# A change to a kernel

A Trainium2 kernel in Tile. Each change is traced through the code before it is run; then its result is given, and at the end why.

## The inputs

From the reference program:

~~~python
D_MODEL = 1024
BATCH = 1
SEQ = 1024
DEPTH = 1
DEC_BATCH = 1
DEC_SEQ = 1024
PAST_LEN = 128
HEAD_DIM = 64
A_HEADS = 8
A_KV = 2
B_HEADS = 8
B_KV = 2
A_WIDTH = A_HEADS * HEAD_DIM
B_WIDTH = B_HEADS * HEAD_DIM
WINDOW = 128
BLOCK = 128
N_META = 16
GRID_W = 64
ROPE_THETA = 10000.0
LN_EPS = 1e-5
RMS_EPS = 1e-6
NEG_INF = -1e30
ALPHA = (2.0 * DEPTH) ** 0.25
BETA = (8.0 * DEPTH) ** -0.25
IN_SPLITS = (A_HEADS * HEAD_DIM, A_KV * HEAD_DIM, A_KV * HEAD_DIM, A_WIDTH,
             B_HEADS * HEAD_DIM, B_KV * HEAD_DIM, B_KV * HEAD_DIM, B_WIDTH,
             D_MODEL, D_MODEL)
D_IN = sum(IN_SPLITS)
kernel_name = "hybrid_window_axial_gqa_encoder"
_drawn_inputs = setup_inputs
def setup_inputs(seed: int = 0) -> dict:
    key = jax.random.key(seed)
    ks = jax.random.split(key, 13)
    f32 = jnp.float32
    return {
        "x_prompt": jax.random.normal(ks[0], (BATCH, SEQ, D_MODEL), f32),
        "x_sample": jax.random.normal(ks[1], (DEC_BATCH, DEC_SEQ, D_MODEL), f32),
        "meta_tokens": jax.random.normal(ks[2], (N_META, D_MODEL), f32),
        "w_in": jax.random.normal(ks[3], (DEPTH, D_MODEL, D_IN), f32) * D_MODEL ** -0.5,
        "attn_a_sink": jax.random.normal(ks[4], (DEPTH, A_HEADS), f32) * 0.5,
        "q_norm_b": 1.0 + 0.02 * jax.random.normal(ks[5], (DEPTH, HEAD_DIM), f32),
        "k_norm_b": 1.0 + 0.02 * jax.random.normal(ks[6], (DEPTH, HEAD_DIM), f32),
        "w_branch_a": jax.random.normal(ks[7], (DEPTH, A_WIDTH, D_MODEL), f32) * (A_WIDTH ** -0.5 * BETA),
        "w_branch_b": jax.random.normal(ks[8], (DEPTH, B_WIDTH, D_MODEL), f32) * (B_WIDTH ** -0.5 * BETA),
        "w_out": jax.random.normal(ks[9], (DEPTH, D_MODEL, D_MODEL), f32) * (D_MODEL ** -0.5 * BETA),
        "ln_gain": 1.0 + 0.02 * jax.random.normal(ks[10], (DEPTH, D_MODEL), f32),
        "ln_bias": 0.02 * jax.random.normal(ks[11], (DEPTH, D_MODEL), f32),
    }
def setup_inputs(seed=0):
    import zlib
    import numpy as np
    out = dict(_drawn_inputs(seed))
    spreads = {}
    factors = {'meta_tokens': 8.0,
     'w_in': 4.794,
     'attn_a_sink': 8.0,
     'q_norm_b': 8.0,
     'k_norm_b': 8.0,
     'w_branch_a': 5.43,
     'w_branch_b': 8.0,
     'w_out': 4.8,
     'ln_gain': 2.919,
     'ln_bias': 2.83}
    for name, (base, spread) in spreads.items():
        noise = np.random.default_rng([zlib.crc32(name.encode()), seed]).standard_normal(out[name].shape)
        drawn = base * np.exp(spread * noise) if base else spread * noise
        out[name] = __import__('jax').numpy.asarray(drawn.astype(out[name].dtype))
    for name, factor in factors.items():
        out[name] = (out[name] * factor).astype(out[name].dtype)
    return out
~~~

## The kernel

This version passes the check below.

~~~python
from contextlib import ExitStack
import heapq
import math
import re
from types import SimpleNamespace
import numpy as np
import concourse.bass as bass
from concourse import mybir
from concourse._compat import with_exitstack
F32 = mybir.dt.float32
F32R = mybir.dt.float32r
BF16 = mybir.dt.bfloat16
I32 = mybir.dt.int32
AF = mybir.ActivationFunctionType
ALU = mybir.AluOpType
AX = mybir.AxisListType
PSUM = bass.MemoryType.PSUM
DRAM = bass.MemoryType.DRAM
P = 128
D = 1024
S = 1024
NT = S // P
KT = D // P
HD = 64
NH = 8
NKV = 2
G = 4
NM = 16
CK = 512
NC = S // CK
CT = CK // P
XF = 3
WF, WF1 = 3, 8
GSPLIT = 1
XSUB = (False, True)
DELAY = {
    "pe": {"pe": 0.0, "act": 0.2, "dve": 0.2, "pool": 0.22, "dma": 0.2},
    "act": {"pe": 0.28, "act": 0.13, "dve": 0.15, "pool": 0.18, "dma": 0.18},
    "dve": {"pe": 0.26, "act": 0.13, "dve": 0.13, "pool": 0.16, "dma": 0.15},
    "pool": {"pe": 0.15, "act": 0.08, "dve": 0.09, "pool": 0.1, "dma": 0.15},
}
TABLES = {AF.Exp: "exp", AF.Tanh: "exp", AF.Sigmoid: "sigmoid"}
TABLE_LOAD = 1.28
DMA_ISSUE, DMA_START, DMA_DONE = 0.475, 1.1, 0.9
PB = (4, 3, 3)
OFF = (3, 3)
ROPE_TAGS = (("rq1", 1), ("rq2", 1), ("rqo", 2))
EARLY = (3.7, 10.0)
LEAD = 4.55
WSUB = (0, 1, 1, 1)
BOOST = {"rotate": 12, "silu": 12, ("fillq", 0): 2.3, ("fillz", 0): 0.4, ("max", 0): 1.8, ("maxima", 0): 1.8, ("shift", 1): -1.2,
         ("scores", 0): 1.3, ("split_p", 1): -0.6, ("values", 0): -4.9, ("scale_z", 0): 4.1}
POOL_SPLITS = ()
ALPHA = 2.0 ** 0.25
SCALE = HD ** -0.5
NEG = -1e30
COL = {"qa": 0, "ka": 512, "za": 768, "qb": 1280, "kb": 1792, "zb": 2048, "ga": 2560, "gb": 3584}
def constants():
    def table(pos, dim):
        inv = (np.float32(10000.0) ** (-np.arange(0, dim, 2, dtype=np.float32) / np.float32(dim))).astype(np.float32)
        ang = pos.astype(np.float32)[:, None] * inv[None]
        return np.cos(ang), np.sin(ang)
    def ta(pos):
        c, s = table(pos, 64)
        return np.stack([np.concatenate([c, c], 1), np.concatenate([-s, s], 1)], 1)
    def tb(row, col):
        cr, sr = table(row, 32)
        cc, sc = table(col, 32)
        return np.stack([np.concatenate([cr, cr, cc, cc], 1), np.concatenate([-sr, sr, -sc, sc], 1)], 1)
    tok = np.arange(S)
    meta = np.arange(NM)
    tiles = lambda t: np.ascontiguousarray(t.reshape(NT, P, 2, HD).transpose(1, 0, 2, 3)).astype(np.float32)
    c = {}
    c["rope_a"] = tiles(ta(tok + NM))
    c["rope_b"] = tiles(tb(tok // 64, tok % 64))
    c["rope_ma"] = ta(meta).astype(np.float32)
    c["rope_mb"] = tb(meta - NM, meta - NM).astype(np.float32)
    m = np.zeros((P, 400), np.float32)
    q = np.arange(P)[:, None]
    k = np.arange(P)[None, :]
    m[:, 0:128] = np.where(k >= q, 0.0, NEG)
    m[:, 256:384] = np.where(k <= q, 0.0, NEG)
    c["mask"] = m
    c["delta"] = -np.eye(NH, dtype=np.float32)
    o = np.zeros((10, NKV, CK), np.float32)
    o[:8] = 1.0
    c["ones"] = o
    c["ident"] = np.eye(P, dtype=np.float32)
    return c
class View:
    def __init__(self, buf, shape, dims, box, steps=()):
        self.buf, self.shape, self.dims, self.box, self.steps = buf, tuple(shape), dims, box, steps
    def _with(self, shape, dims, box, *step):
        return View(self.buf, shape, dims, box, self.steps + (step,))
    def __getitem__(self, idx):
        full = idx if isinstance(idx, tuple) else (idx,)
        full += (slice(None),) * (len(self.shape) - len(full))
        shape, dims, box = [], [], list(self.box)
        for i, n, r in zip(full, self.shape, self.dims):
            one = not isinstance(i, slice)
            l, h, _ = (i, i + 1, 1) if one else i.indices(n)
            if r is not None:
                box[r] = (box[r][0] + l, box[r][0] + h)
            if not one:
                shape.append(h - l)
                dims.append(r)
        return self._with(shape, dims, box, "__getitem__", (idx,), {})
    def rearrange(self, pattern, **sizes):
        left, right = (re.findall(r"\([^)]*\)|\S+", side) for side in pattern.split("->"))
        size, dim = dict(sizes), {}
        for group, n, r in zip(left, self.shape, self.dims):
            names = group.strip("()").split()
            known = [size[k] for k in names if k in size]
            for k in names:
                size.setdefault(k, n // math.prod(known))
                dim[k] = r if len(names) == 1 else None
        groups = [g.strip("()").split() for g in right]
        return self._with([math.prod(size[k] for k in g) for g in groups],
                          [dim[g[0]] if len(g) == 1 else None for g in groups], self.box, "rearrange", (pattern,), sizes)
    def bitcast(self, dtype):
        return self._with(self.shape, self.dims, self.box, "bitcast", (dtype,), {})
    def unsqueeze(self, i):
        put = lambda t, v: (*t[:i], v, *t[i:])
        return self._with(put(self.shape, 1), put(self.dims, None), self.box, "unsqueeze", (i,), {})
    def to_broadcast(self, shape):
        return self._with(shape, [None] * len(shape), self.box, "to_broadcast", (shape,), {})
    def real(self):
        ap = self.buf.real
        for name, a, k in self.steps:
            ap = getattr(ap, name)(*a, **k)
        return ap
class Buf:
    def __init__(self, make, space):
        self.make, self.space, self.real, self.uses, self.before, self.ring = make, space, None, [], (), None
        self.over, self.tag = False, None
class Op:
    def __init__(self, eng, name, a, k, cost, views):
        self.eng, self.name, self.a, self.k, self.cost, self.views = eng, name, a, k, cost, views
        self.deps, self.end, self.left, self.next, self.ready = {}, None, 0, [], 0.0
class Engine:
    def __init__(self, plan, real, name):
        self.plan, self.real, self.id = plan, real, name
    def __getattr__(self, name):
        return lambda *a, **k: self.plan.record(self, name, a, k)
class Plan:
    def __init__(self, nc):
        self.ops, self.rings, self.key = [], {}, 0.0
        self.engines = [Engine(self, e, n) for e, n in
                        ((nc.tensor, "pe"), (nc.scalar, "act"), (nc.vector, "dve"), (nc.gpsimd, "pool"), (nc.sync, "dma"))]
        self.free = {e.id: 0.0 for e in self.engines}
        self.bus, self.tables = 0.0, None
    def tile(self, pool, shape, dtype, tag=None, name=None, bufs=1, space="sbuf"):
        name = name or tag
        buf = Buf(lambda: pool.tile(shape, dtype, name=name, **({"tag": tag, "bufs": bufs} if tag else {})), space)
        if tag is None:
            buf.real = buf.make()
        else:
            ring = buf.ring = self.rings.setdefault((id(pool), tag), [])
            buf.tag = tag
            ring.append(buf)
            for o in ring[-1 - bufs:-bufs]:
                o.over = True
            buf.before = [u[0] for o in ring[-1 - bufs:-bufs] + ring[-2 - bufs:-1 - bufs] for u in o.uses]
        return View(buf, shape, range(len(shape)), [(0, n) for n in shape])
    def record(self, eng, name, a, k):
        outs = [k[n] for n in ("out", "accum_out") if n in k]
        if "out" not in k:
            outs.insert(0, a[0])
        views = [v for v in (*a, *k.values()) if isinstance(v, View)]
        op = Op(eng, name, a, k, self.price(eng.id, name, outs[0], views, k), views)
        op.key, op.tables = self.key, TABLES.get(k.get("func", a[2] if name == "activation" and len(a) > 2 else None))
        for v in views:
            assert not v.buf.over, "the slot of a tile is given away before its last use"
            w = any(v is o for o in outs)
            bank = v.buf.space == "psum"
            if w:
                op.deps.update(dict.fromkeys(v.buf.before))
            for d, box, dw in v.buf.uses:
                if d is not op and (bank and d.eng is not eng or (w or dw) and all(
                        l < y and x < h for (l, h), (x, y) in zip(v.box, box))):
                    op.deps[d] = None
        for v in views:
            v.buf.uses.append((op, v.box, any(v is o for o in outs)))
        self.ops.append(op)
    @staticmethod
    def price(eng, name, out, views, k):
        n = max(math.prod(v.shape[1:]) for v in views)
        o = math.prod(out.shape[1:])
        psum = any(v.buf.space == "psum" for v in views)
        if eng == "pe":
            return max(0.107, o * (2 if name == "transpose" else 1) / 2400 + 0.003)
        if eng == "act":
            return (0.052 if psum else 0.093) + o / 1200
        if eng == "pool":
            return 0.06 + n / 960 if name == "affine_select" else 0.1 + n * 0.00217
        if eng == "dma":
            return math.prod(out.shape) * 4 / 360e3
        fast = not psum and (name == "tensor_copy" or name == "tensor_scalar" and n > 64)
        return 0.068 + n / (1920 if fast else 960)
    @staticmethod
    def delay(d, op):
        if d.eng.id == "dma":
            return DMA_DONE
        return DELAY[d.eng.id][op.eng.id]
    def issue(self):
        done = []
        wait = {e: [] for e in self.free}
        ready = {e: [] for e in self.free}
        for i, op in enumerate(self.ops):
            op.num = (op.key, i)
            for d in op.deps:
                if d.end is None:
                    d.next.append(op)
                    op.left += 1
                else:
                    op.ready = max(op.ready, d.end + self.delay(d, op))
            if not op.left:
                heapq.heappush(wait[op.eng.id], (op.ready, op.num))
        for _ in self.ops:
            t, e = min((self.free[e] if ready[e] else max(self.free[e], wait[e][0][0]), e)
                       for e in self.free if ready[e] or wait[e])
            while wait[e] and wait[e][0][0] <= t:
                heapq.heappush(ready[e], heapq.heappop(wait[e])[1])
            op = self.ops[heapq.heappop(ready[e])[1]]
            if op.tables not in (None, self.tables):
                self.tables = op.tables
                t += TABLE_LOAD
            self.free[e] = op.end = t + op.cost
            if e == "dma":
                self.free[e] = t + DMA_ISSUE
                op.end = self.bus = max(self.bus, t + DMA_START) + op.cost
            for n in op.next:
                n.ready = max(n.ready, op.end + self.delay(op, n))
                n.left -= 1
                if not n.left:
                    heapq.heappush(wait[n.eng.id], (n.ready, n.num))
            done.append(op)
        for op in done:
            for v in op.views:
                b = v.buf
                if b.real is None:
                    for o in b.ring[:b.ring.index(b) + 1]:
                        if o.real is None:
                            o.real = o.make()
            real = lambda v: v.real() if isinstance(v, View) else v
            getattr(op.eng.real, op.name)(*map(real, op.a), **{k: real(v) for k, v in op.k.items()})
        self.ops = []
@with_exitstack
def encoder(ctx, tc, d, out):
    plan = Plan(tc.nc)
    nc = SimpleNamespace(**dict(zip(("tensor", "scalar", "vector", "gpsimd", "sync"), plan.engines)))
    ctx.enter_context(tc.manual_schedule())
    dma = nc.sync.dma_start
    act = nc.scalar.activation
    tt = nc.vector.tensor_tensor
    ptt = nc.gpsimd.tensor_tensor
    mm = nc.tensor.matmul
    def pool(name, bufs, stack=ctx, space="sbuf", **k):
        if space != "sbuf":
            k["space"] = PSUM if space == "psum" else DRAM
        p = stack.enter_context(tc.tile_pool(name=name, bufs=bufs, **k))
        return SimpleNamespace(tile=lambda shape, dtype, tag=None, name=None, bufs=bufs: plan.tile(
            p, shape, dtype, tag, name, bufs, space))
    const = pool("const", 1)
    dram = pool("scratch", 1, space="dram")
    wp = pool("w", 1)
    xp = pool("x", 2)
    ps_b = pool("psb", 1, space="psum")
    def load(pool_, name, shape, src, **k):
        t = pool_.tile(shape, F32, name=name, **k)
        dma(t, src)
        return t
    ysc = [[dram.tile([P, 4, P], F32, name=f"ysc{b}_{i}") for i in range(2 * NT)] for b in range(2)]
    gsc = [[dram.tile([P, 512], F32, name=f"gsc{i}_{c}") for c in range(4)] for i in range(2 * NT)]
    def misc():
        return bank("st", 2)
    def bank(tag, bufs, n=512):
        return ps_b.tile([P, n], F32, tag=tag, bufs=bufs)
    def rsqrt_steps(pool, x, n, rows, tag):
        y = pool.tile([P, n], F32, tag=tag + "y", name=tag + "y")[:rows]
        a = pool.tile([P, n], F32, tag=tag + "a", name=tag + "a")[:rows]
        ts, stt = nc.vector.tensor_scalar, nc.vector.scalar_tensor_tensor
        steps = [
            lambda: ts(out=y.bitcast(I32), in0=x.bitcast(I32), scalar1=1, scalar2=None, op0=ALU.logical_shift_right),
            lambda: ts(out=y.bitcast(I32), in0=y.bitcast(I32), scalar1=-1, scalar2=0x5F3759DF, op0=ALU.mult, op1=ALU.add),
        ]
        if n == 1:
            h = pool.tile([P, 1], F32, tag=tag + "h")[:rows]
            return y, steps + [lambda: ts(out=h, in0=x, scalar1=-0.5, scalar2=None, op0=ALU.mult)] + 3 * [
                lambda: stt(out=a, in0=y, scalar=h, in1=y, op0=ALU.mult, op1=ALU.mult),
                lambda: stt(out=y, in0=a, scalar=1.5, in1=y, op0=ALU.add, op1=ALU.mult),
            ]
        steps += 3 * [
            lambda: tt(out=a, in0=y, in1=y, op=ALU.mult),
            lambda: stt(out=a, in0=a, scalar=-0.5, in1=x, op0=ALU.mult, op1=ALU.mult),
            lambda: stt(out=y, in0=a, scalar=1.5, in1=y, op0=ALU.add, op1=ALU.mult),
        ]
        return y, steps
    def rsqrt(*args):
        y, steps = rsqrt_steps(*args)
        for step in steps:
            step()
        return y
    def weight(pool, src, kt, tag, sub=None):
        cols = src.shape[1]
        hi = pool.tile([P, kt, cols], F32R, tag=tag + "h")
        lo = pool.tile([P, kt, cols], F32R, tag=tag + "l")
        n = min(cols, 512)
        def piece(k, o):
            f = stage()
            dma(f, src[k * P:(k + 1) * P, o:o + n])
            act(hi[:, k, o:o + n], f, AF.Copy)
            (sub or tt)(out=lo[:, k, o:o + n], in0=f, in1=hi[:, k, o:o + n].bitcast(F32), op=ALU.subtract)
        return (hi, lo), [lambda k=k, o=o: piece(k, o) for o in range(0, cols, n) for k in range(kt)]
    def load_weight(*args, **k):
        w, pieces = weight(*args, **k)
        for piece in pieces:
            piece()
        return w
    def x_tile():
        return [xp.tile([P, KT, P], F32R, tag="x" + e) for e in "hl"]
    def load_x(src, x=None, k0=0, sub=None):
        hi, lo = x = x or x_tile()
        for k in range(0, src.shape[1], 4):
            f = xp.tile([P, 4, P], F32, tag="xf", bufs=XF)
            dma(f, src[:, k:k + 4])
            r = slice(k0 + k, k0 + k + 4)
            act(hi[:, r], f, AF.Copy)
            (sub or tt)(out=lo[:, r], in0=f, in1=hi[:, r].bitcast(F32), op=ALU.subtract)
        return x
    def project(ps, x, w, kt, c0, n, start=True, stop=True):
        xh, xl = x
        wh, wl = w
        for k in range(kt):
            mm(ps, lhsT=xh[:, k], rhs=wh[:, k, c0:c0 + n], start=start and k == 0, stop=False)
            mm(ps, lhsT=xh[:, k], rhs=wl[:, k, c0:c0 + n], start=False, stop=False)
            mm(ps, lhsT=xl[:, k], rhs=wh[:, k, c0:c0 + n], start=False, stop=stop and k == kt - 1)
    def rope(pool, b, src, tab, nh, rows, tags):
        t1, t2, o = (pool.tile([P, nh, HD], F32, tag=tag, name="rope_" + tag, bufs=n)[:rows] for tag, n in tags)
        C, Sn = tab
        tt(out=t1, in0=src, in1=C.unsqueeze(1).to_broadcast([rows, nh, HD]), op=ALU.mult)
        nb, w = (1, 32) if b == 0 else (2, 16)
        s4 = src.rearrange("p h (b s w) -> p h b s w", b=nb, s=2)
        o4 = t2.rearrange("p h (b s w) -> p h b s w", b=nb, s=2)
        n4 = Sn.rearrange("p (b s w) -> p b s w", b=nb, s=2)
        for s in range(2):
            nb4 = n4[:, :, s].unsqueeze(1).to_broadcast([rows, nh, nb, w])
            tt(out=o4[:, :, :, s], in0=s4[:, :, :, 1 - s], in1=nb4, op=ALU.mult)
        if b:
            ptt(out=t1, in0=t1, in1=t2, op=ALU.add)
        def finish(rstd=None):
            if rstd is None:
                ptt(out=o, in0=t1, in1=t2, op=ALU.add)
            else:
                tt(out=o, in0=t1, in1=rstd.unsqueeze(2).to_broadcast([rows, nh, HD]), op=ALU.mult)
            return o
        return finish
    def rms_steps(pool, src, nh, rows, tag):
        sq = pool.tile([P, nh, HD], F32, tag=tag + "s", name=tag + "sq", bufs=1)[:rows]
        act(sq, src, AF.Square)
        ms = pool.tile([P, nh], F32, tag=tag + "ms", name=tag + "ms")[:rows]
        rstd, steps = rsqrt_steps(pool, ms, nh, rows, tag)
        steps = [lambda: nc.vector.reduce_sum(out=ms, in_=sq, axis=AX.X),
                 lambda: nc.vector.tensor_scalar(out=ms, in0=ms, scalar1=1.0 / HD, scalar2=1e-6, op0=ALU.mult, op1=ALU.add)] + steps
        return rstd, steps
    def w_in(c):
        return d["w_in"][:, c:c + 512]
    def gates(x, i, c, w, bank_, pool_, tag=("sg", 2), later=None):
        pg = bank(*bank_)
        project(pg, x, w, KT, 0, 512)
        sg = pool_.tile([P, 512], F32, tag=tag[0], name="sg", bufs=tag[1])
        def store(src=sg):
            act(sg, src, AF.Sigmoid)
            dma(gsc[i][c], sg)
        if later is None:
            store(pg)
        else:
            act(sg, pg, AF.Copy)
            later.append(store)
    GATE = [COL[n] + h for h in (0, 512) for n in ("ga", "gb")]
    ac_ctx, first = ExitStack(), ExitStack()
    ac = pool("ac", 1, ac_ctx)
    ws = pool("ws", 1, first)
    wk = pool("wk1", 2, first)
    stage = lambda: wk.tile([P, 512], F32, tag="wf", bufs=WF1)
    wkv, kv_pieces = weight(ws, d["wkv"], KT, "w2")
    x = x_tile()
    for k in (0, 4):
        load_x(d["xt"][0][:, k:k + 4], x, k)
        for piece in kv_pieces[k:k + 4]:
            piece()
    x1 = load_x(d["xt"][1])
    ident = load(const, "ident", [P, P], d["ident"])
    def rope_tile(b):
        return ac.tile([P, NT, 2, HD], F32, tag=f"rope{b}", bufs=1)
    def fold(o, src, g):
        rows, nt = src.shape[0], src.shape[1]
        ptt(out=o[:, :, 0], in0=src[:, :, 0], in1=g[:rows].unsqueeze(1).to_broadcast([rows, nt, HD]), op=ALU.mult)
        g4 = g[:rows].rearrange("p (b s w) -> p b s w", b=2, s=2)
        for t in range(nt):
            s4 = src[:, t, 1].rearrange("p (b s w) -> p b s w", b=2, s=2)
            o4 = o[:, t, 1].rearrange("p (b s w) -> p b s w", b=2, s=2)
            for s in range(2):
                ptt(out=o4[:, :, s], in0=s4[:, :, s], in1=g4[:, :, 1 - s], op=ALU.mult)
        return o
    gains = ac.tile([P, 2, HD], F32, name="gains")
    for i, n in enumerate(("qg", "kg")):
        dma(gains[:, i], d[n].to_broadcast([P, HD]))
    rope_a = rope_tile(0)
    dma(rope_a, d["rope_a"])
    rope_bk = rope_tile(1)
    dma(rope_bk, d["rope_b"])
    fold(rope_bk, rope_bk, gains[:, 1])
    scratch = lambda name, shape: [[[dram.tile(shape, F32, name=f"{name}{b}{g}{c}") for c in range(NC)] for g in range(2)]
                                   for b in range(2)]
    kd1 = [[[dram.tile([P, NKV, S], F32, name=f"kd1a{g}")] for g in range(2)], scratch("kd1", [P, NKV, CK])[1]]
    kd2 = scratch("kd2", [74, NKV, CK])
    vd = scratch("vd", [P, CT, NKV, P])
    def keys_values(ps, rows, tabs, s1, vs):
        kps = [ps[:, b * 256:b * 256 + 128].rearrange("p (v e) -> p v e", v=NKV) for b in range(2)]
        vps = ps.rearrange("p (b c) -> p b c", b=2)[:, :, 128:256].rearrange("p b (v e) -> p b v e", v=NKV)
        rstd, steps = rms_steps(wk, kps[1], NKV, rows, "rq")
        rotated = [rope(wk, b, kps[b], tabs[b], NKV, rows, (ROPE_TAGS, (("ra1", 1), ("ra2", 1), ("rao", 2)))[b]) for b in range(2)]
        act(vs[:, :, :, 0:64], vps, AF.Copy)
        tt(out=vs[:, :, :, 64:128], in0=vps, in1=vs[:, :, :, 0:64].bitcast(F32), op=ALU.subtract)
        for step in steps:
            step()
        kd = [rotated[0](), rotated[1](rstd)]
        tr = bank("tr", 2)[:, 0:2 * P].rearrange("p (b t) -> p b t", b=2)[:, :, :rows]
        for b in range(2):
            nc.tensor.transpose(tr[:, b], kd[b].rearrange("p v e -> p (v e)"), ident[:rows, :rows])
        up, dn = slice(0, 64), slice(64, 128)
        act(s1[up, :, 0], tr[up], AF.Copy)
        act(s1[up, :, 1], tr[dn], AF.Copy)
        act(s1[dn, :, 1], tr[dn], AF.Copy)
        tt(out=s1[dn, :, 0], in0=tr[up], in1=s1[up, :, 0].bitcast(F32), op=ALU.subtract)
        tt(out=s1[dn, :, 1], in0=tr[dn], in1=s1[dn, :, 1].bitcast(F32), op=ALU.subtract)
    def meta():
        xm = xp.tile([P, KT, NM], F32, tag="xf", name="xm", bufs=XF)
        dma(xm, d["metat"])
        rope_m = [load(ac, "rope_ma", [NM, 1, 2, HD], d["rope_ma"].unsqueeze(1)),
                  load(ac, "rope_mb", [NM, 1, 2, HD], d["rope_mb"].unsqueeze(1))]
        fold(rope_m[1], rope_m[1], gains[:, 1])
        xm_ = [wk.tile([P, KT, NM], F32R, tag="xm" + e, bufs=1) for e in "hl"]
        nc.vector.tensor_copy(xm_[0], xm)
        tt(out=xm_[1], in0=xm, in1=xm_[0].bitcast(F32), op=ALU.subtract)
        psm = misc()[:NM]
        project(psm, xm_, wkv, KT, 0, 512)
        s1 = wk.tile([P, 2, NKV, P], F32R, tag="s1")[:, :, :, :NM]
        sv = wk.tile([P, 2, NKV, P], F32R, tag="sv")[:NM]
        keys_values(psm, NM, [(r[:, 0, 0], r[:, 0, 1]) for r in rope_m], s1, sv)
        for b in range(2):
            (k1, k2), v = mk[b], vm[b]
            for t in (k1, k2, v):
                nc.vector.memset(t.bitcast(F32), 0.0)
            nc.vector.memset(k2[64:72, :, 0:NM + 1].bitcast(F32), 1.0)
            nc.vector.memset(k2[64:74, :, NM:NM + 1].bitcast(F32), 1.0)
            nc.vector.tensor_copy(k1[:, :, 0:NM], s1[:, b].bitcast(F32))
            nc.vector.tensor_copy(k2[0:64, :, 0:NM], s1[0:64, b].bitcast(F32))
            for r in (0, 32):
                nc.vector.tensor_copy(v[r:r + NM], sv[:, b].bitcast(F32))
            for g in range(2):
                for c in range(NC):
                    dma(kd2[b][g][c][64:74], d["ones"])
    mk = [(ac.tile([P, NKV, 32], F32R, name=f"mk1{b}"), ac.tile([74, NKV, 32], F32R, name=f"mk2{b}")) for b in range(2)]
    vm = [ac.tile([64, NKV, P], F32R, name=f"vm{b}") for b in range(2)]
    mask = ac.tile([P, 400], BF16, name="mask")
    xrow = ac.tile([P, NH], F32, name="xrow")
    sink8 = ac.tile([P, NH], F32, name="sink8")
    skh = ac.tile([1, NH], F32R, name="skh")
    skl = ac.tile([1, NH], F32, name="skl")
    mbuf = [ac.tile([P, 74], F32, name=f"mbuf{i}") for i in range(3)]
    def attention_constants():
        m = wk.tile([P, 512], F32, tag="sg", name="maskf")[:, 0:400]
        dma(m, d["mask"])
        nc.vector.tensor_copy(mask, m)
        dma(xrow[64:72], d["delta"])
        dma(sink8, d["sink"].to_broadcast([P, NH]))
        nc.vector.tensor_scalar_mul(sink8, sink8, 1.0 / SCALE)
        nc.vector.tensor_copy(skh, sink8[0:1])
        tt(out=skl, in0=sink8[0:1], in1=skh.bitcast(F32), op=ALU.subtract)
        dma(xrow[72:73], skh.bitcast(F32))
        dma(xrow[73:74], skl)
        for t in mbuf:
            nc.vector.memset(t, 0.0)
            nc.vector.memset(t[:, 72:74], 1.0)
    wg = []
    w, late = {}, []
    wg[:] = [load_weight(p_, w_in(c), KT, tag) for p_, tag, c in ((ws, "w3", GATE[0]), (wp, "w1", GATE[1]))]
    for i in range(2 * NT):
        g, t = i // NT, i % NT
        nx = x
        ps = misc()
        project(ps, x, wkv, KT, 0, 512)
        if i + 1 < 2 * NT:
            nx = load_x(d["xt"][i + 1]) if i else x1
        s1 = wk.tile([P, 2, NKV, P], F32R, tag="s1")
        sv = wk.tile([P, 2, NKV, P], F32R, tag="sv")
        keys_values(ps, P, [(r[:, t, 0], r[:, t, 1]) for r in (rope_a, rope_bk)], s1, sv)
        ch, j = t // CT, t % CT
        cs = slice(j * P, (j + 1) * P)
        for b in range(2):
            dma(kd1[b][g][ch if b else 0][:, :, cs if b else slice(t * P, (t + 1) * P)], s1[:, b].bitcast(F32))
            dma(kd2[b][g][ch][0:64, :, cs], s1[0:64, b].bitcast(F32))
            dma(vd[b][g][ch][:, j], sv[:, b].bitcast(F32))
        gates(x, i, 1, wg[1], ("o", 1), wk)
        if i == 2 * NT - 1:
            w[0, 1] = load_weight(wp, w_in(COL["za"]), KT, "w1")
        if i >= 2 * NT - 2:
            late.append(x)
        else:
            gates(x, i, 0, wg[0], ("pj", 1), wk)
        if i == 2:
            meta()
            attention_constants()
        if i == 4:
            w[0, 0] = load_weight(wp, w_in(COL["qa"]), KT, "w0")
        x = nx
    gates(late[0], 2 * NT - 2, 0, wg[0], ("pj", 1), wk)
    early = load_x(d["xt"][0])
    gates(late[1], 2 * NT - 1, 0, wg[0], ("o", 1), wk)
    plan.issue()
    first.close()
    att = ExitStack()
    kvp = pool("kv", 3, att, reuse_waits="tile")
    wk = pool("wk", 2, att, reuse_waits="tile")
    stage = lambda: xp.tile([P, 512], F32, tag="wf", bufs=WF)
    line = []
    def at(time, fn, boost=None):
        line.append((time, len(line), fn, BOOST.get(boost, 0.0)))
    chunks = {}
    def window(t):
        return max(t - 1, 0), min(t + 2, NT)
    def chunk(b, g, e, c):
        if (b, g, e, c) not in chunks:
            if e == 2:
                t = kvp.tile([P, CT, NKV, P], F32R, tag="v", name="v")
                dma(t.bitcast(F32), vd[b][g][c])
            elif e == 1:
                t = kvp.tile([P, NKV, CK], F32R, tag="k2", name="k2")
                dma(t[0:74].bitcast(F32), kd2[b][g][c])
            else:
                t = kvp.tile([P, NKV, CK], F32R, tag="k1", name="k1", bufs=4)
                if b:
                    dma(t.bitcast(F32), kd1[1][g][c])
                else:
                    lo, hi = window(c)
                    n = (hi - lo) * P
                    dma(t[:, :, 0:n].bitcast(F32), kd1[0][g][0][:, :, lo * P:hi * P])
                    nc.gpsimd.tensor_copy(t[:, :, n:n + NM], mk[0][0][:, :, 0:NM].bitcast(F32))
            chunks[b, g, e, c] = t
        return chunks[b, g, e, c]
    def block_proj(b, g, t, blk, t0, ln):
        ps = []
        def fetch():
            blk["x"] = early if (b, g, t) == (0, 0, 0) else load_x(d["xt"][g * NT + t], sub=XSUB[b] and ptt)
        def fill(which, i):
            if i == 0:
                ps.append(bank("o" if which and (b, g, t) == (0, 0, 0) else "pj", 1))
            xh, xl = blk["x"]
            wh, wl = w[b, which]
            mm(ps[-1], lhsT=xh[:, i], rhs=wh[:, i], start=i == 0, stop=False)
            mm(ps[-1], lhsT=xh[:, i], rhs=wl[:, i], start=False, stop=False)
            mm(ps[-1], lhsT=xl[:, i], rhs=wh[:, i], start=False, stop=i == KT - 1)
        def rotate():
            q3 = ps[0].rearrange("p (h e) -> p h e", h=NH)
            if b:
                blk["rstd"], blk["steps"] = rms_steps(wk, q3, NH, P, "rq")
            blk["rot"] = rope(wk, b, q3, (rqs[b][:, t, 0], rqs[b][:, t, 1]), NH, P, ROPE_TAGS)
        def rotated():
            blk["q"] = blk["rot"](blk.get("rstd")).rearrange("p h e -> p (h e)")
        def silu():
            z = blk["z"] = wk.tile([P, 512], F32, tag="z", name="z")
            act(z, ps[1], AF.Tanh, scale=0.5)
            nc.vector.scalar_tensor_tensor(out=z, in0=z, scalar=1.0, in1=ps[1], op0=ALU.add, op1=ALU.mult)
        at(t0 - 0.7 * ln, fetch, ("fetch", b))
        for k in range(KT):
            at(t0 + 0.5 + k * (ln * 0.7 - 0.5) / KT, lambda k=k: fill(0, k), ("fillq", b))
            at(t0 + ln + 0.2 + k * ln * 0.8 / KT, lambda k=k: fill(1, k), ("fillz", b))
        at(t0 + ln * 0.7 + 0.1, rotate, "rotate")
        if b:
            for i in range(13):
                at(t0 + ln * 0.7 + 1.0 + 0.35 * i, lambda i=i: blk["steps"][i](), ("rotated", b))
            at(t0 + ln * 0.7 + 6.0, rotated, ("rotated", b))
        else:
            at(t0 + ln * 0.7 + 0.5, rotated, ("rotated", b))
        at(t0 + ln + ln * 0.8 + 0.2, silu, "silu")
    def unit(b, g, t, kvh, blk, t0, ln):
        key_chunk = lambda e, c: chunk(b, g, e, c)
        nr = 74 if b == 0 else 72
        nm = NM + 1 if b == 0 else NM
        tiles = list(range(NT)) if b else [j for j in (t - 1, t, t + 1) if 0 <= j < NT]
        ns = len(tiles) + 1
        par = (2 * (NT * (2 * b + g) + t) + kvh) % 3
        s = {}
        up, dn = slice(0, 64), slice(64, 128)
        def queries():
            s["mx"] = wk.tile([P, 2, G], F32, tag="mx", name="mx")
            tr = bank("tr", 2).rearrange("p (c q) -> p c q", c=4)[:, 0:2]
            for c in range(2):
                nc.tensor.transpose(tr[:, c], blk["q"][:, (2 * kvh + c) * P:(2 * kvh + c + 1) * P], ident)
            q1 = s["q1"] = wk.tile([P, 512], F32R, tag="q1", name="q1", bufs=3)
            q2 = s["q2"] = wk.tile([P, 512], F32R, tag="q2", name="q2", bufs=3)
            q1p = q1.rearrange("p (c s q) -> p c s q", c=2, s=2)
            q2p = q2.rearrange("p (c s q) -> p c s q", c=2, s=2)
            act(q1p[up, :, 0], tr[up], AF.Copy)
            act(q1p[dn, :, 1], tr[dn], AF.Copy)
            act(q1p[dn, :, 0], tr[up], AF.Copy)
            act(q1p[up, :, 1], tr[dn], AF.Copy)
            tt(out=q2p[up, :, 0], in0=tr[up], in1=q1p[up, :, 0].bitcast(F32), op=ALU.subtract)
            tt(out=q2p[up, :, 1], in0=tr[dn], in1=q1p[dn, :, 1].bitcast(F32), op=ALU.subtract)
        def maxima_a(h2):
            mx = s["mx"]
            lo, hi = window(t)
            n = (hi - lo) * P
            ww = n + NM
            m0 = 0 if t > 0 else P
            sx = bank("sx", 1, 1024).rearrange("p (h k) -> p h k", h=2)
            for h in range(2):
                mm(sx[:, h, 0:ww], lhsT=s["q1"][:, (h2 + h) * P:(h2 + h + 1) * P], rhs=key_chunk(0, t)[:, kvh, 0:ww],
                   start=True, stop=True)
            for h in range(2):
                junk = wk.tile([P, 400], BF16, tag="junk", name="junk", bufs=1)
                wm = n if t == NT - 1 else ww
                nc.vector.tensor_tensor_reduce(
                    out=junk[:, 0:wm], in0=sx[:, h, 0:wm], in1=mask[:, m0:m0 + wm], op0=ALU.add, op1=ALU.max,
                    scale=1.0, scalar=-3e38, accum_out=mx[:, 0, h2 + h:h2 + h + 1])
            if t == NT - 1:
                nc.vector.reduce_max(out=mx[:, 1, h2:h2 + 2], in_=sx[:, :, n:ww], axis=AX.X)
                if h2:
                    tt(out=mx[:, 0], in0=mx[:, 0], in1=mx[:, 1], op=ALU.max)
        def maxima_b(h):
            mx, q_h = s["mx"], s["q1"][:, h * P:(h + 1) * P]
            sx = bank("sx", 1, 1024)
            for c in range(NC):
                mm(sx[:, c * 512:(c + 1) * 512], lhsT=q_h, rhs=key_chunk(0, c)[:, kvh], start=True, stop=True)
            nc.vector.reduce_max(out=mx[:, 0, h:h + 1], in_=sx, axis=AX.X)
        def maxima_meta():
            mx = s["mx"]
            trm = bank("tr", 2)[:, 0:G * NM].rearrange("p (h m) -> p h m", h=G)
            for i in range(G):
                mm(trm[:, i], lhsT=s["q1"][:, i * P:(i + 1) * P], rhs=mk[b][0][:, kvh, 0:NM], start=True, stop=True)
            nc.vector.reduce_max(out=mx[:, 1], in_=trm, axis=AX.X)
        def maxima():
            mx = s["mx"]
            tt(out=mbuf[par][:, 64 + kvh * G:64 + (kvh + 1) * G], in0=mx[:, 0],
               in1=mx[:, 1] if b else sink8[:, kvh * G:(kvh + 1) * G], op=ALU.max)
        def shift():
            q2 = s["q2"]
            tr = bank("tr", 2)[0:74, 0:P]
            nc.tensor.transpose(tr, mbuf[par], ident)
            for h in range(G):
                act(q2[64:nr, h * P:(h + 1) * P], tr[64:nr], AF.Copy, scale=xrow[64:nr, kvh * G + h:kvh * G + h + 1])
        def scores(i):
            j = NT if i == 0 else tiles[i - 1]
            m = 32 if i == 0 else P
            if i == 0:
                k1, k2 = (k[0:r, kvh] for k, r in zip(mk[b], (P, nr)))
            else:
                part = lambda c, o: c[:, kvh, o * P:(o + 1) * P]
                k1 = part(key_chunk(0, j // CT), j % CT) if b else part(key_chunk(0, t), j - window(t)[0])
                k2 = part(key_chunk(1, j // CT), j % CT)[0:nr]
            pst = bank("st", 2)[0:m]
            mm(pst, lhsT=k1, rhs=s["q1"], start=True, stop=False)
            mm(pst, lhsT=k2, rhs=s["q2"][0:nr], start=False, stop=True)
            p = wk.tile([P, 512], F32, tag="p", name="p", bufs=PB[0])[0:m]
            ph = wk.tile([P, 512], F32R, tag="ph", name="ph", bufs=PB[1])
            s[i] = [p, ph]
            act(p, pst, AF.Exp, scale=SCALE)
            if b == 0 and i and j != t:
                sg = 1 if j < t else -1
                p3 = p.rearrange("p (h q) -> p h q", h=G)
                nc.gpsimd.affine_select(out=p3, in_=p3, pattern=[[0, G], [-sg, P]], base=0,
                                        channel_multiplier=sg, compare_op=ALU.is_ge, fill=0.0)
            else:
                act(ph[0:m], pst, AF.Exp, scale=SCALE)
        def split_p(i):
            p, ph = s[i]
            j = NT if i == 0 else tiles[i - 1]
            if i == 0:
                tt(out=ph[32:64], in0=p, in1=ph[0:32].bitcast(F32), op=ALU.subtract)
                return
            if b == 0 and j != t:
                nc.vector.tensor_copy(ph, p)
            pl = wk.tile([P, 512], F32R, tag="pl", name="pl", bufs=PB[2])
            (ptt if b and i in POOL_SPLITS else tt)(out=pl, in0=p, in1=ph.bitcast(F32), op=ALU.subtract)
            s[i].append(pl)
        def sums(i):
            p = s[i][0]
            if i == 0:
                return
            if i == 2:
                s["acc"] = wk.tile([P, 512], F32, tag="acc", name="acc")
                ptt(out=s["acc"], in0=s[1][0], in1=p, op=ALU.add)
                ptt(out=s["acc"][0:nm], in0=s["acc"][0:nm], in1=s[0][0][0:nm], op=ALU.add)
            elif i > 2:
                ptt(out=s["acc"], in0=s["acc"], in1=p, op=ALU.add)
        def values(i):
            if i == 0:
                s["o"] = bank("o", 1)
                mm(s["o"], lhsT=vm[b][:, kvh], rhs=s[0][1][0:64], start=True, stop=False)
                return
            _, ph, pl = s[i]
            vt = key_chunk(2, tiles[i - 1] // CT)[:, tiles[i - 1] % CT, kvh]
            mm(s["o"], lhsT=vt, rhs=ph, start=False, stop=False)
            mm(s["o"], lhsT=vt, rhs=pl, start=False, stop=i == ns - 1)
        def gather():
            o4 = s["o"].rearrange("p (a s q) -> p a s q", a=2, s=2)
            oc = wk.tile([P, 2, P], F32, tag="oc", name="oc", bufs=1)
            yu = s["yu"] = wk.tile([P, 2, P], F32, tag="yu", name="yu", bufs=1)
            act(oc[up], o4[dn, :, 0], AF.Copy)
            act(oc[dn], o4[up, :, 1], AF.Copy)
            tt(out=yu[up], in0=o4[up, :, 0], in1=oc[up], op=ALU.add)
            tt(out=yu[dn], in0=o4[dn, :, 1], in1=oc[dn], op=ALU.add)
        def row_sums():
            rs = s["rs"] = wk.tile([P, G], F32, tag="rs", name="rs")
            tr = bank("tr", 2)
            for h in range(G):
                nc.tensor.transpose(tr[:, h * P:(h + 1) * P], s["acc"][:, h * P:(h + 1) * P], ident)
            nc.vector.reduce_sum(out=rs, in_=tr.rearrange("p (h q) -> p h q", h=G), axis=AX.X)
        def scale_z():
            rs = s["rs"]
            nc.vector.reciprocal(rs, rs)
            zr = s["zr"] = wk.tile([P, G, HD], F32, tag="zr", name="zr", bufs=1)
            ptt(out=zr, in0=blk["z"].rearrange("p (h e) -> p h e", h=NH)[:, kvh * G:(kvh + 1) * G],
                in1=rs.unsqueeze(2).to_broadcast([P, G, HD]), op=ALU.mult)
        def gate():
            tr = bank("tr", 2)
            for c in range(2):
                nc.tensor.transpose(tr[:, c * P:(c + 1) * P], s["zr"][:, 2 * c:2 * c + 2].rearrange("p h e -> p (h e)"), ident)
            y = wk.tile([P, 2, P], F32, tag="y", name="y")
            nc.vector.scalar_tensor_tensor(out=y, in0=tr[:, 0:256].rearrange("p (c q) -> p c q", c=2), scalar=0.5,
                                           in1=s["yu"], op0=ALU.mult, op1=ALU.mult)
            dma(ysc[b][g * NT + t][:, 2 * kvh:2 * kvh + 2], y)
        slot = ln / ns
        lead = LEAD
        e = t0 - EARLY[b]
        if b:
            at(e - 13.4, queries, ("queries", b))
            for h in range(G):
                at(e - 11.2 + 1.4 * h, lambda h=h: maxima_b(h), ("max", b))
            at(e - 9, maxima_meta, ("maxima_meta", b))
        else:
            at(e - 12.5, queries, ("queries", b))
            at(e - 10.3, lambda: maxima_a(0), ("max", b))
            at(e - 8.3, lambda: maxima_a(2), ("max", b))
        at(e - 6.3, maxima, ("maxima", b))
        at(e - 5.5, shift, ("shift", b))
        for i in range(ns):
            ti = t0 + i * slot
            at(ti - lead, lambda i=i: scores(i), ("scores", b))
            at(ti - lead + 1.0, lambda i=i: split_p(i), ("split_p", b))
            at(ti - lead + 1.05, lambda i=i: sums(i), ("sums", b))
            at(ti, lambda i=i: values(i), ("values", b))
        at(t0 + ln - slot + 0.45, gather, ("gather", b))
        at(t0 + ln + 1.4, row_sums, ("row_sums", b))
        at(t0 + ln + 2.4, scale_z, ("scale_z", b))
        at(t0 + ln + 5.0, gate, ("gate", b))
    rope_bq = rope_tile(1)
    dma(rope_bq, d["rope_b"])
    fold(rope_bq, rope_bq, gains[:, 0])
    rqs = [rope_a, rope_bq]
    def weight_b(i, t0):
        c = COL[("qb", "zb")[i]]
        pieces = []
        def piece(k):
            if k == 0:
                w[1, i], pieces[:] = weight(wp, w_in(c), KT, f"w{i}", (None, ptt)[WSUB[i]])
            pieces[k]()
        for k in range(KT):
            at(t0 + 0.9 * k, lambda k=k: piece(k))
    clock, last = 0.0, 10.3
    for b in range(2):
        for g in range(2):
            for t in range(NT):
                blk = {}
                ln = 16.0 if b or (g == 1 and t == NT - 1) else 10.3
                block_proj(b, g, t, blk, clock - min(3, 2.6 + 0.2 * t if b > g else 3) * last, last)
                for kvh in range(NKV):
                    unit(b, g, t, kvh, blk, clock + kvh * ln, ln)
                if (b, g) == (0, 1) and t == NT - 2:
                    weight_b(0, clock - 3.0)
                    weight_b(1, clock + 2 * ln - 11)
                nb, ng = (b, g + 1) if g == 0 else (b + 1, 0)
                if nb < 2:
                    for e in range(3):
                        for c in range(NC):
                            if t == NT - 1 and (c == 0 or e == 0 and nb):
                                at(clock + 0.1 * e + 0.2 * c, lambda e=e, c=c, nb=nb, ng=ng: chunk(nb, ng, e, c))
                clock, last = clock + 2 * ln, ln
    for time, _, fn, boost in sorted(line, key=lambda e: e[:2]):
        plan.key = time - boost
        fn()
    plan.key = 1e6
    raw = []
    wg = [load_weight(wp, w_in(GATE[2 + i]), KT, f"w{i}", (None, ptt)[WSUB[2 + i]]) for i in range(2)]
    x = load_x(d["xt"][0])
    for i in range(2 * NT):
        nx = load_x(d["xt"][i + 1]) if i + 1 < 2 * NT else None
        for c in range(2):
            if i <= GSPLIT:
                gates(x, i, 2 + c, wg[c], ("pj", 1), wk, (ROPE_TAGS + (("rqs", 1),))[2 * i + c], raw)
            else:
                gates(x, i, 2 + c, wg[c], ("st", 2), wk)
        x = nx
        if i == GSPLIT:
            plan.key = 2e6
            for store in raw:
                store()
            plan.issue()
            att.close()
            ac_ctx.close()
            wd = pool("wd", 1, reuse_waits="tile")
            wk = pool("wk3", 2, reuse_waits="tile")
            wb = [weight(wd, d[n], 4, n) for n in ("wba", "wbb")]
            lnp = [wk.tile([P, D], F32, name=n, bufs=1) for n in ("ln_gain", "ln_bias")]
            pieces = [p for _, ps in wb for p in ps]
            wb = [u for u, _ in wb]
        if i > GSPLIT:
            for p in pieces[:2]:
                p()
            pieces = pieces[2:]
    for p in pieces:
        p()
    wo = [load_weight(wp, d["w_out"][:, c * 512:(c + 1) * 512], KT, f"w{c}") for c in range(2)]
    for t, n in zip(lnp, ("ln_gain", "ln_bias")):
        dma(t, d[n].to_broadcast([P, D]))
    def load_y(i):
        y = x_tile()
        for b in range(2):
            load_x(ysc[b][i], y, 4 * b)
        sg = wk.tile([P, 4, 512], F32, tag="sg")
        for c in range(4):
            dma(sg[:, c], gsc[i][c])
        return y, sg
    nxt = load_y(0)
    for i in range(2 * NT):
        y, sg = nxt
        mh, ml = (wk.tile([P, KT, P], F32R, tag="m" + e, bufs=1) for e in "hl")
        xr = wk.tile([P, D], F32, tag="xr")
        sx = bank("sx", 1, 1024)
        us = [bank("pj", 1), bank("o", 1), sx[:, 0:512], sx[:, 512:1024]]
        for c in range(4):
            half, b = c // 2, c % 2
            project(us[c], [t[:, 4 * b:4 * b + 4] for t in y], wb[b], 4, half * 512, 512)
        for c in range(4):
            tt(out=sg[:, c], in0=us[c], in1=sg[:, c], op=ALU.mult)
        if i + 1 < 2 * NT:
            nxt = load_y(i + 1)
        dma(xr, d["xtok"][i * P:(i + 1) * P])
        for half in range(2):
            m = sg[:, 2 * half]
            ptt(out=m, in0=m, in1=sg[:, 2 * half + 1], op=ALU.add)
            tr = bank("tr", 2)
            for c in range(4):
                nc.tensor.transpose(tr[:, c * P:(c + 1) * P], m[:, c * P:(c + 1) * P], ident)
            r = slice(4 * half, 4 * half + 4)
            tr = tr.rearrange("p (c q) -> p c q", c=4)
            act(mh[:, r], tr, AF.Copy)
            tt(out=ml[:, r], in0=tr, in1=mh[:, r].bitcast(F32), op=ALU.subtract)
        stats = wk.tile([P, 2, 6], F32, tag="stats")
        for c in range(2):
            pw = misc()
            project(pw, (mh, ml), wo[c], KT, 0, 512)
            xc = xr[:, c * 512:(c + 1) * 512]
            nc.vector.scalar_tensor_tensor(out=xc, in0=xc, scalar=ALPHA, in1=pw, op0=ALU.mult, op1=ALU.add)
            nc.vector.bn_stats(out=stats[:, c], in_=xc)
        mv = wk.tile([P, 2], F32, tag="mv")
        nc.vector.bn_aggr(out=mv, in_=stats)
        nc.vector.tensor_scalar(out=mv[:, 1:2], in0=mv[:, 1:2], scalar1=1e-5, scalar2=None, op0=ALU.add)
        stt = nc.vector.scalar_tensor_tensor
        stt(out=xr, in0=xr, scalar=mv[:, 0:1], in1=lnp[0], op0=ALU.subtract, op1=ALU.mult)
        rstd = rsqrt(wk, mv[:, 1:2], 1, P, "ln")
        for c in range(2):
            cs = slice(c * 512, (c + 1) * 512)
            stt(out=xr[:, cs], in0=xr[:, cs], scalar=rstd, in1=lnp[1][:, cs], op0=ALU.mult, op1=ALU.add)
            dma(out[i // NT][0, (i % NT) * P:(i % NT + 1) * P, cs], xr[:, cs])
    plan.issue()
_OUTS = [((1, 1024, 1024), "float32"), ((1, 1024, 1024), "float32")]
def kernel(**inputs):
    import concourse.bacc as _bacc
    import concourse.tile as _tile
    from concourse import mybir as _mybir
    from concourse.bass_utils import run_bass_kernel_spmd as _run
    a = {n: np.asarray(v) for n, v in inputs.items()}
    xs = np.concatenate([a["x_prompt"][0], a["x_sample"][0]], 0)
    arrs = {
        "xt": xs.reshape(2 * NT, P, KT, P).transpose(0, 3, 2, 1),
        "xtok": xs,
        "metat": a["meta_tokens"].reshape(NM, KT, P).transpose(2, 1, 0),
        "w_in": a["w_in"][0],
        "wkv": np.concatenate([a["w_in"][0][:, c:c + 256] for c in (COL["ka"], COL["kb"])], 1),
        "sink": a["attn_a_sink"],
        "qg": a["q_norm_b"],
        "kg": a["k_norm_b"],
        "wba": a["w_branch_a"][0],
        "wbb": a["w_branch_b"][0],
        "w_out": a["w_out"][0],
        "ln_gain": a["ln_gain"],
        "ln_bias": a["ln_bias"],
        **constants(),
    }
    nc = _bacc.Bacc("TRN2", target_bir_lowering=False, num_devices=1)
    arrays, args = {}, {}
    for name, v in arrs.items():
        v = np.ascontiguousarray(v)
        arrays[f"in_{name}_dram"] = v
        args[name] = nc.dram_tensor(f"in_{name}_dram", v.shape, _mybir.dt.from_np(v.dtype), kind="ExternalInput").ap()
    outs = []
    for i, (shape, dtype) in enumerate(_OUTS):
        dt = _mybir.dt.from_np(np.dtype(dtype))
        outs.append(nc.dram_tensor(f"out_{i}_dram", shape, dt, kind="ExternalOutput").ap())
    with _tile.TileContext(nc) as tc:
        encoder(tc, args, outs)
    r = _run(nc, [arrays], core_ids=[0])
    return tuple(r.results[0][f"out_{i}_dram"] for i in range(len(_OUTS)))
~~~

## The check

Each version is built for the chip and then run in the instruction-level simulator with its race detector on. The run must end, and the outputs must be finite and agree with the reference within bounds. A version can fail by a data race, a semaphore race, a deadlock, NaN or inf, wrong values, a read of memory that it has not written, or a refusal by the build. The simulator fills memory that was never written with NaN and refuses most reads of bytes that still belong to an earlier tile. Tile gives a tile its slot at its first write; tiles of one tag take their slots in the order in which the code first writes them, while other ready work may be reordered; a deadlock over slots is found when the kernel is built.

## Change 1, to the kernel above

~~~diff
--- before.py
+++ after.py
@@ -463,7 +463,8 @@
                 for c in range(NC):
                     dma(kd2[b][g][c][64:74], d["ones"])
     mk = [(ac.tile([P, NKV, 32], F32R, name=f"mk1{b}"), ac.tile([74, NKV, 32], F32R, name=f"mk2{b}")) for b in range(2)]
-    vm = [ac.tile([64, NKV, P], F32R, name=f"vm{b}") for b in range(2)]
+    vm = [ac.tile([P, NKV, P], F32R, name=f"vm{b}") for b in range(2)]
+    phm = [ac.tile([P, 512], F32R, name=f"phm{i}") for i in range(2)]
     mask = ac.tile([P, 400], BF16, name="mask")
     xrow = ac.tile([P, NH], F32, name="xrow")
     sink8 = ac.tile([P, NH], F32, name="sink8")
@@ -481,6 +482,8 @@
         tt(out=skl, in0=sink8[0:1], in1=skh.bitcast(F32), op=ALU.subtract)
         dma(xrow[72:73], skh.bitcast(F32))
         dma(xrow[73:74], skl)
+        for t in phm:
+            nc.vector.memset(t.bitcast(F32), 0.0)
         for t in mbuf:
             nc.vector.memset(t, 0.0)
             nc.vector.memset(t[:, 72:74], 1.0)
@@ -664,7 +667,7 @@
             mm(pst, lhsT=k1, rhs=s["q1"], start=True, stop=False)
             mm(pst, lhsT=k2, rhs=s["q2"][0:nr], start=False, stop=True)
             p = wk.tile([P, 512], F32, tag="p", name="p", bufs=PB[0])[0:m]
-            ph = wk.tile([P, 512], F32R, tag="ph", name="ph", bufs=PB[1])
+            ph = wk.tile([P, 512], F32R, tag="ph", name="ph", bufs=PB[1]) if i else phm[kvh]
             s[i] = [p, ph]
             act(p, pst, AF.Exp, scale=SCALE)
             if b == 0 and i and j != t:
@@ -698,7 +701,7 @@
         def values(i):
             if i == 0:
                 s["o"] = bank("o", 1)
-                mm(s["o"], lhsT=vm[b][:, kvh], rhs=s[0][1][0:64], start=True, stop=False)
+                mm(s["o"], lhsT=vm[b][:, kvh], rhs=s[0][1], start=True, stop=False)
                 return
             _, ph, pl = s[i]
             vt = key_chunk(2, tiles[i - 1] // CT)[:, tiles[i - 1] % CT, kvh]
~~~

### Trace

1. The hunks, in order.
 - `vm[b]` grows from 64 to 128 partitions. Its free size stays 2\*128\*4 = 1024 B.
 - `phm[0..1]` are new untagged `[P, 512]` F32R tiles in `ac`, 2048 B per partition each.
 - `attention_constants` memsets both `phm` tiles on VectorE.
 - `scores(0)` takes `phm[kvh]` instead of a slot of tag `ph` (3 slots).
 - `values(0)` reads all 128 partitions of it against `vm[b][:, kvh]`.

2. Who writes `vm` rows 64:128? `for t in (k1, k2, v): nc.vector.memset(t.bitcast(F32), 0.0)` covers the whole tile, now 128 rows. The later copies write rows 0:16 and 32:48. Rows 64:128 stay zero.

3. Who writes all of `phm`? The memset covers rows 0:128. `act(ph[0:m], pst, AF.Exp, scale=SCALE)` has m = 32, and `split_p(0)` writes rows 32:64. Nothing writes rows 64:128 again, so they hold 0 and add 0\*0. Rows 16:32 hold finite exps against zero rows of `vm`; rows 48:64, which `split_p(0)` writes, also meet zero rows. The contraction is 128 on both operands, base partition 0, output one bank (512 fp32). The values are unchanged.

4. Can one unit overwrite `phm[kvh]` while another still reads it? First pair, b = 0, ln = 10.3: unit (t=0, kvh=0) has `values(0)` at 0. Unit (t=1, kvh=0) has `scores(0)` at 20.6 - 4.55 = 16.05, so it is recorded later. A middle pair with ln = 16 has 27.45 against 0. kvh = 1 uses the other tile. `record` adds a dependence for overlapping boxes when either access writes, so the new `act` depends on the old `mm` and `tt`. The memset box `[0:128]` likewise precedes every read. Keys with `BOOST` only choose among ready ops. This closes against a race.

5. Does taking i = 0 out of tag `ph` upset the ring? `over` is set when three further tiles have been requested. Requests become fewer, so no slot is given away sooner. `phm` has `ring` None and `real` set at once, so `if b.real is None` skips it. Dependences always point to earlier recorded ops, so no cycle appears.

6. Space, bytes per partition, attention phase.
 - `const` 512; `w` 4\*16384 = 65536.
 - `x`: 16384 for xh/xl, 6144 for xf, 6144 for wf = 28672.
 - `ac`: gains 512, ropes 8192, meta ropes 1024, mk 1024, vm 2048, phm 4096, mask 800, four small tiles 128, mbuf 3\*320 = 960; sum 18784.
 - `kv`: 12288 + 12288 + 16384 = 40960.
 - `wk`: rqs 2048, rms smalls 192, rq1/rq2/rqo 8192, z 4096, mx 64, q1 and q2 12288, junk 800, p 8192, ph 6144, pl 6144, acc 4096, oc and yu 2048, rs 64, zr 1024, y 2048; sum 57440. `gates` there borrows existing tags.
 - Total 211904. The Trainium skill's SBUF page gives 224 - 16 = about 208 KiB, 212992 B. It fits by 1088.

7. Space, first phase: `const`, `w`, `x`, `ac` again give 512 + 65536 + 28672 + 18784 = 113504.
 - `ws`: w2 and w3, each hi and lo of 16384, = 65536.
 - `wk1`: wf 8\*2048 = 16384, rqs 512, smalls 192, rq tags 2048, ra tags 2048, xmh/xml 1024, s1 4096, sv 4096, sg 4096; sum 34496.
 - Total 113504 + 65536 + 34496 = 213536. That is 544 above 212992. Without the two `phm` tiles it was 209440, which fits, so the constant agrees with the passing code.

8. Does x's `wf` (6144 B) count in this phase? Its first use is `stage = lambda: xp.tile(...)` after `first.close()`. Pool `x` is opened before `ac` and stays open throughout. If a pool reserves the sum of its tags, `wf` counts and the phase overflows. If tags take room only when first used, the phase is 207392 and fits. The printed lines do not show which.

9. Space, last phase: 94720 for const, w and x, `wd` 65536, `wk3` 49536; 209792 in all. `ac` is closed there. It closes.

10. Operand legality: memset on VectorE into SBUF through an F32 view, ScalarE writing F32R rows 0:32, TensorE reading SBUF. `ph[32:64]` from rows 0:32 on VectorE keeps the former partitions. Nothing new is illegal.

11. Weighing: data, ordering and ring all hold. The riskiest new access is the 128-row read of `phm[kvh]`, closed by the memset in `attention_constants`. The one open fault is room in the first phase, 544 B over when pools keep their full size for their lifetime. Pools entered as a stack, with `ac` placed above `x`, favour that reading. The forecast is a refusal for space when the build lays out the pools, with a pass as the alternative.

Verdict before the run: the build refuses it (chance of passing: 42 in 100).

### Result

The version was refused by the build.

~~~text
ValueError: Not enough space for pool "wk1" with 33.6875 kb per partition, max_allocated=0 in MemoryType.SB. There was 33 kb per partition left
  Pool allocated at kernel.py:261
  line 917, in kernel: encoder(tc, args, outs)
~~~

## Trying a fix

Steps 7 and 8 found it. Pool "wk1" asks 33.6875 kb, step 7's 34496 B, with 33 kb left: 704 B short, not 544. The two `phm` tiles in `ac` took 4096 B. One fewer `wf` staging slot frees 2048 B and leaves `phm` intact.

~~~diff
--- before.py
+++ after.py
@@ -31,5 +31,5 @@
 CT = CK // P
 XF = 3
-WF, WF1 = 3, 8
+WF, WF1 = 3, 7
 GSPLIT = 1
 XSUB = (False, True)
~~~

`wk1` falls to 32448 B against 33792 B, 1344 B spare. The attention phase, even with 160 B unexplained added to 211904, stays 928 B under 212992. Each `wf` tile is finished inside its own `piece`, so seven slots cannot form a circular wait. The remaining risk is a changed issue order in the first phase exposing a race, or a second fault of the change hidden by the refusal; both look small. Chance of passing: 88 in 100.

The patched version passed the check.

The run confirms that one `wf` slot fewer makes `wk1` fit with `phm` kept, and that no second fault stood behind the refusal; it does not place the 160 B, and the patched version was not run on a chip. The patch cures the shortage. It gives up one staging slot of first-phase weight loading, so fewer loads can be in flight. One `phm` tile for both `kvh` values would also free 2048 B, untested.

## Why change 1 failed

A pool must fit, at its full size, in what the pools still open leave. The message shows that rule; the SBUF page of the Trainium skill gives the total of about 208 KiB. Before the change the slack protected these lines: without `phm`, 37 kb would have been left, 3392 B more than `wk1` needs. Enlarging `vm` from 64 to 128 partitions costs nothing per partition.

On a chip. The build refuses this version, so no program exists and nothing reaches a chip.

The trace in hindsight. Step 7 decided it, with the rest of the case in step 8. Its sum for `wk1` is exact. Step 7 is false in "That is 544 above 212992", and step 11 repeats the figure in "544 B over": the shortage is 704 B. The difference of 160 B lies outside `wk1`, and the printed code does not place it. The margin in step 6, "It fits by 1088", rests on the same limit; if the 160 B are also missing in that phase, it is 928 B.

Step 8 left open whether `wf` of pool `x` counts in the first phase. The result settles that it does: without those 6144 B the phase would fit. Steps 2 to 5, on the data, the ordering and the ring, hold: the patched version keeps every line of the change and passes.

To carry over. When a persistent tile is added to a pool that stays open through several phases, add up each phase in bytes, counting every tag of every open pool, including tags first used later.
